# A change to a kernel

A Trainium2 kernel in raw Bass. Each change is traced through the code before it is run; then its result is given, and at the end why.

## The inputs

From the reference program:

~~~python
D_MODEL = 1024
BATCH = 1
SEQ = 2048
DEPTH = 1
DEC_BATCH = 8
DEC_SEQ = 4
PAST_LEN = 16384
PAGE_SIZE = 128
N_META = 16
W_A = D_MODEL // 2
W_B = D_MODEL - W_A
A_HEADS = 8
A_HEAD_DIM = W_A // A_HEADS
CONV_W = 4
RG_C = 8.0
B_HEADS = 4
B_DK = W_B // B_HEADS
B_DV = W_B // B_HEADS
CHUNK = 64
D_FF = 4 * D_MODEL
IN_COLS = 2 * W_A + 4 * W_B
EPS = 1e-6
F_MIN = 1e-30
kernel_name = "hymba_rglru_hgrn2_decoder_step"
_drawn_inputs = setup_inputs
def setup_inputs(seed: int = 0) -> dict:
    key = jax.random.key(seed)
    ks = jax.random.split(key, 24)
    nrm = jax.random.normal
    f32 = jnp.float32
    u_a = jax.random.uniform(ks[13], (DEPTH, W_A), f32, 0.9, 0.999)
    return {
        "x_prompt": nrm(ks[0], (BATCH, SEQ, D_MODEL), f32),
        "x_sample": nrm(ks[1], (DEC_BATCH, DEC_SEQ, D_MODEL), f32),
        "state_rglru_h": 0.5 * nrm(ks[2], (DEPTH, DEC_BATCH, W_A), f32),
        "state_rglru_conv": nrm(ks[3], (DEPTH, DEC_BATCH, CONV_W - 1, W_A), f32),
        "state_hgrn2": 0.3 * nrm(ks[4], (DEPTH, DEC_BATCH, B_HEADS, B_DK, B_DV), f32),
        "meta_tokens": nrm(ks[5], (N_META, D_MODEL), f32),
        "ln_mix": 1.0 + 0.02 * nrm(ks[6], (DEPTH, D_MODEL), f32),
        "w_in": nrm(ks[7], (DEPTH, D_MODEL, IN_COLS), f32) * D_MODEL ** -0.5,
        "conv_w": nrm(ks[8], (DEPTH, CONV_W, W_A), f32) * CONV_W ** -0.5,
        "conv_b": 0.02 * nrm(ks[9], (DEPTH, W_A), f32),
        "w_rg_a": nrm(ks[10], (DEPTH, A_HEADS, A_HEAD_DIM, A_HEAD_DIM), f32) * A_HEAD_DIM ** -0.5,
        "b_rg_a": 0.02 * nrm(ks[11], (DEPTH, A_HEADS, A_HEAD_DIM), f32),
        "w_rg_x": nrm(ks[12], (DEPTH, A_HEADS, A_HEAD_DIM, A_HEAD_DIM), f32) * A_HEAD_DIM ** -0.5,
        "b_rg_x": 0.02 * nrm(ks[14], (DEPTH, A_HEADS, A_HEAD_DIM), f32),
        "rg_lambda": jnp.log(u_a / (1.0 - u_a)),
        "hgrn_lb": 0.5 * nrm(ks[15], (DEPTH, W_B), f32),
        "hgrn_norm": 1.0 + 0.02 * nrm(ks[16], (DEPTH, B_DV), f32),
        "w_out": nrm(ks[17], (DEPTH, D_MODEL, D_MODEL), f32) * D_MODEL ** -0.5,
        "ln_mlp": 1.0 + 0.02 * nrm(ks[18], (DEPTH, D_MODEL), f32),
        "w_up": nrm(ks[19], (DEPTH, D_MODEL, D_FF), f32) * D_MODEL ** -0.5,
        "w_down": nrm(ks[20], (DEPTH, D_FF, D_MODEL), f32) * D_FF ** -0.5,
        "ln_final": 1.0 + 0.02 * nrm(ks[21], (D_MODEL,), f32),
    }
def setup_inputs(seed=0):
    import zlib
    import numpy as np
    out = dict(_drawn_inputs(seed))
    spreads = {}
    factors = {'meta_tokens': 4.618,
     'b_rg_a': 8.0,
     'b_rg_x': 8.0,
     'hgrn_norm': 6.452,
     'ln_mlp': 3.385,
     'ln_final': 2.757}
    for name, (base, spread) in spreads.items():
        noise = np.random.default_rng([zlib.crc32(name.encode()), seed]).standard_normal(out[name].shape)
        drawn = base * np.exp(spread * noise) if base else spread * noise
        out[name] = __import__('jax').numpy.asarray(drawn.astype(out[name].dtype))
    for name, factor in factors.items():
        out[name] = (out[name] * factor).astype(out[name].dtype)
    return out
~~~

## The kernel

This version passes the check below. Parts that the changes do not touch are left out, as marked.

~~~python
from contextlib import ExitStack
import numpy as np
import concourse.bass as bass
from concourse import mybir
F32 = mybir.dt.float32
F32R = mybir.dt.float32r
I32 = mybir.dt.int32
ALU = mybir.AluOpType
ACT = mybir.ActivationFunctionType
P = 128
DM = 1024
KB = DM // P
META, SEQ = 16, 2048
NSEQ, SLEN = 8, 4
NSMP = NSEQ * SLEN
HEADS = 4
# ... lines 17 to 23 left out
GROUPS = 8
PAIRS = 4
PASSES = 3
HALVES = 28
STREAM = GROUPS * HALVES
# ... lines 29 to 39 left out
TH = [1024, META + SEQ - 1024 + NSMP]
# ... lines 41 to 44 left out
TMAX = TH[1]
MW = [328, 352, 360]
# ... lines 47 to 55 left out
NCH = 8
# ... lines 57 to 73 left out
X, Z, Y, V_ = range(4)
# ... lines 75 to 78 left out
RIGHT = {1: 0, 6: 1, 7: 2, 5: 3, 2: 4, 3: 5, 4: 6}
B11, T2, T3, T1, B21, B22, T4 = range(7)
UP_SEQ = [[(i, j) for j in range(2) for i in UP_ORDER],
          [(i, j) for i in UP_ORDER[:4] for j in range(2)] + [(i, j) for j in range(2) for i in UP_ORDER[4:]]]
PAIR_A = ["r22", "q22", "hi5", "r11", "hi2", "q11", "hi0", "hi3", "hi1", "r21", "hi4", "q21", "hi6"]
FRONT_D = ["sZ", "sY", "sV"]
PAIR_D = ["c12", "m12", "r12", "t2", "lo5", "lo2", "t3", "lo0", "lo3", "t1", "c21", "lo1", "lo4", "t6", "lo6"]
def _a_seq(fronts):
    both = [(j, n) for j in range(2) for n in PAIR_A]
    at = 0 if fronts else PAIR_A.index("r21")
# ... lines 89 to 96 left out
def up_no(q, g, i, j):
    return product_no(q, g, UP_SEQ[abreast(q, g)].index((i, j)))
def down_no(q, g, j, i):
    return product_no(q, g, UPS + len(ORDER) * j + ORDER.index(i))
# ... lines 101 to 105 left out
def dve_no(q, g, j, name):
    seq = D_SEQ[abreast(q, g)]
    return len(seq) * (GROUPS * q + g) + seq.index((j, name)) + 1
def half_no(q, g, h):
    return STREAM * q + HALVES * g + h
def half_loads(h):
    at = h % HALVES
    per_group = 10 if h % 4 < 2 else 11
    mine = sum(1 if a < UPS else 2 for a in range(h % 4, at + 1, 4))
    return per_group * (h // HALVES) + mine
def _chain(first, then, *, lag):
    return [(n, k) for kb in range(4 + lag) for n, k in [(f, kb) for f in first] + [(then, kb - lag)] if 0 <= k < 4]
RIGHT_D = []
for _q in range(PASSES):
    _n = lambda *names: list(names) if _q == 0 else [n for n in names if n[0] != "n" or (_q == 1 and n[-1] == "2")]
    _steps = [(n, kb) for n in _n("n11") + ["lo0"] for kb in range(4)]
    if _q:
        _steps += [(n, kb) for n in _n("n12") + ["t3", "lo3"] for kb in range(4)]
    else:
        _steps += _chain(["n12", "t3"], "lo3", lag=1)
    _steps += _chain(_n("n22") + ["t2"], "lo2", lag=1)
    _steps += _chain(["lo5", "t1"], "lo1", lag=1)
    _steps += [(n, kb) for n in _n("n21") + ["lo4"] for kb in range(4)]
# ... lines 129 to 134 stand in the diff
    return len(RIGHT_A) * q + RIGHT_A.index((name, kb)) + 1
def unit_no(p, blk, t):
    if p == 0 and blk < FIRST_BLOCKS:
        return FIRST_BLOCKS * t + blk
    return p * UNITS0 + blk * NT[p] + t
def out_no(p, m, t):
    return p * UNITS0 + OUT0 * NT[p] + OUT_UNITS[p].index((m, t))
# ... lines 142 to 237 left out
    at, n = {}, 0
# ... lines 239 to 251 left out
def build(nc, ins, outs):
    (xT, wall, par_d, wra_d, wrx_d, h0_d, cs_d, ss_d, ident_d, mask_d, smask_d) = ins
    (y_d, hp_d, cp_d, sp_d, hs_d, csn_d, ssn_d) = outs
    kept_hi = nc.dram_tensor("kept_hi", [MLP0, P, DM], F32, kind="Internal").ap()
    kept_lo = nc.dram_tensor("kept_lo", [MLP0, P, DM], F32, kind="Internal").ap()
# ... lines 257 to 262 stand in the diff
            return stack.enter_context(nc.sbuf_tensor(name, shape, dt))
        def sem(name):
            return ctx.enter_context(nc.semaphore(name))
# ... lines 266 to 268 left out
        with ExitStack() as rounded:
            dense_ = sb("dense", [P, 2 * KB * TMAX], F32R, stack=rounded)
        dense_f = sb("dense_f", [P, 2 * KB * TMAX])
        xy = sb("xy", [P, KB, TMAX])
# ... lines 273 to 325 left out
        with ExitStack() as rounded:
            right_ = sb("right", [P, 48 * MW[2]], F32R, stack=rounded)
        right_f = sb("right_f", [P, 48 * MW[2]])
# ... lines 329 to 343 left out
        summed = [sem(f"summed{g}") for g in range(GROUPS)]
        copied = [sem(f"copied{g}") for g in range(GROUPS)]
# ... lines 346 to 383 left out
        q_spread = sem("q_spread")
        y_hi = sem("y_hi")
        y_ready = sem("y_ready")
# ... lines 387 to 392 stand in the diff
        left_normed = sem("left_normed")
        left_kept = sem("left_kept")
        next_normed = sem("next_normed")
# ... lines 396 to 398 left out
        product_done = sem("product_done")
        product_read = sem("product_read")
        basis = sem("basis")
# ... lines 402 to 421 left out
        def up_source(g, i, j):
            b0, e = blocks_of(g)
# ... lines 424 to 428 left out
        def down_source(g, j, i):
            b0, e = blocks_of(g)
# ... lines 431 to 437 left out
        def sum_sources(g):
            b0, e = blocks_of(g)
# ... lines 440 to 451 left out
        def unused_half(eng, h):
            if h < 4 or STREAM <= h < STREAM + 4:
                eng.wait_ge(unit_done, out_no(h // STREAM, KB - 2 + h % 4 // 2, 2) + 1)
# ... lines 455 to 457 left out
            eng.wait_ge(product_done, product_no(q, g, at if at < UPS else UPS + 2 * (at - UPS) + 1))
# ... lines 459 to 465 left out
        def acc(q, b, t):
# ... lines 467 to 470 left out
            return xy[:, b, c0:c0 + w]
        def quadrants(q, j):
            return acc(q, j, 0), acc(q, j, 1), acc(q, j + PAIRS, 0), acc(q, j + PAIRS, 1)
        def raw(q, half, t, kb):
            w = MW[q]
            if q == 2:
                return acc(2, 4 * half + kb, t)
            if q == 0:
                if (half, t) == (0, 0):
                    return right_f[:, (48 + kb) * w:(49 + kb) * w]
                if (half, t) == (0, 1):
                    return xy[:, kb, LEFT:LEFT + w]
                at = (40 if t == 0 else 44) + kb
                return dense_f[:, at * w:(at + 1) * w]
            c = [MW[1], MW[1] + MW[2]]
            if t == 1:
                return xy[:, kb, c[half]:c[half] + w]
            return xy[:, 4 + 2 * half + kb // 2, c[kb % 2]:c[kb % 2] + w]
        def right(q, i, kb):
            w = MW[q]
            if i == T4:
# ... lines 492 to 497 stand in the diff
            return dense_[:, at * w:(at + 1) * w], dense_[:, (14 + at) * w:(15 + at) * w]
        def hb(q, i):
            w = MW[q]
            if q == 0:
                return dense_f[:, (36 + i) * w:(37 + i) * w]
            return hb_late[:, i * w:(i + 1) * w]
        def f_square(q, n):
# ... lines 505 to 511 left out
            return dense_f[:, at:at + w]
# ... lines 513 to 550 left out
        def _(sync):
            def load(n):
                sync.dma_start(w_st[:, n % 2, :], wall[n]).then_inc(w_in[n % 2], 16)
            def load_half(h):
# ... lines 555 to 563 left out
                for d in range(2):
                    j, i = divmod(2 * (at - UPS) + d, len(ORDER))
# ... lines 566 to 573 left out
            def load_small(p):
# ... lines 575 to 581 left out
                    return
                for g in range(3):
                    sync.dma_start(smask[NSMP * g:NSMP * (g + 1), :], smask_d[TAIL:T8, :]).then_inc(smp_in, 16)
                sync.dma_start(h0[:, :, :], h0_d).then_inc(smp_in, 16)
# ... lines 586 to 591 stand in the diff
            load(1)
            for b in range(1, KB, 2):
                load_x0(1, b)
            sync.dma_start(ident[:, :], ident_d).then_inc(const_in, 16)
# ... lines 596 to 606 left out
            for h in range(4, STREAM):
                sync.wait_ge(w_ready, MLP0 + h - 3)
                load_half(h)
                for g in range(EARLY_SUMS, GROUPS):
                    n = h - 2 * HALVES * (g - EARLY_SUMS) - 6
                    if n % 2 == 0 and 0 <= n < 16:
                        sum_copy(sync, g, n // 2)
            sync.wait_ge(product_done, product_no(0, GROUPS - 1, UPS - 1))
# ... lines 615 to 618 left out
            for b in range(KB):
                sync.wait_ge(y_out, b + 1)
                sync.dma_start(y_d[b, :, META:LEFT], xy[:, b, META:LEFT]).then_inc(stored, 16)
# ... lines 622 to 636 left out
            for n, b in enumerate(OUT_ORDER):
                sync.wait_ge(y_ready, y_no(1, NT[1] - 1, n))
                sync.dma_start(xy[:, b, 0:TH[1]], xT[b, :, TH[0]:TH[0] + TH[1]]).then_inc(x_in[b], 16)
            sync.wait_ge(unit_done, out_no(1, 0, 0) + 1)
            for h in range(STREAM, 3 * STREAM):
# ... lines 642 to 647 stand in the diff
                    n += 1
                    sync.wait_ge(y_out, n)
                    c0 = mlp_cols(2, t)
                    sync.dma_start(y_d[b, :, TH[0] + c0:TH[0] + c0 + MW[2]], acc(2, b, t)).then_inc(stored, 16)
        @block.gpsimd
        def _(pool):
# ... lines 654 to 658 left out
            def split(n):
                slot = n % 2
                pool.wait_ge(w_split, n + 1)
                pool.tensor_tensor(w_lo[:, slot, :], w_st[:, slot, :], w_hi[:, slot, :].bitcast(F32),
                                   ALU.subtract).then_inc(w_ready, 1)
            def split_half(h):
                pool.wait_ge(w_split, MLP0 + h + 1)
                pool.tensor_tensor(w_place(w_lo, h), w_place(w_st, h), w_place(w_hi, h).bitcast(F32),
                                   ALU.subtract).then_inc(w_ready, 1)
# ... lines 668 to 670 left out
            def sum_low(g):
                pool.wait_ge(copied[g], 16 * 8)
                for sums, w, a1, a2 in sum_sources(g):
                    pool.dma_start(flat(sums[g, 0]), a2[:, w:2 * w], accum_op=ALU.add).then_inc(summed[g], 16)
                    pool.dma_start(flat(sums[g, 2]), a2[:, 0:w], accum_op=ALU.add).then_inc(summed[g], 16)
# ... lines 676 to 706 left out
            def add_input_square(b):
# ... lines 708 to 711 left out
                pool.tensor_tensor(rs[:, 0:th], rs[:, 0:th] if b > 1 else sq[0][:, 0:th], sq[b % 2][:, 0:th],
                                   ALU.add).then_inc(x_acc, 1)
# ... lines 714 to 716 left out
            pool.wait_ge(w_ready, MLP0 + STREAM)
# ... lines 718 to 721 left out
            pool.wait_ge(product_done, down_no(0, GROUPS - 1, PAIRS - 1, ORDER[2]))
# ... lines 723 to 725 left out
            pool.wait_ge(product_done, down_no(0, GROUPS - 1, PAIRS - 1, ORDER[-1]))
            reload(1, 1)
            for b in squares:
                add_input_square(b)
            for n in range(2, MLP0):
                consumed(pool, 1, n - 2)
                reload(n, n % 2)
            for h in range(STREAM, 3 * STREAM):
                split_half(h)
        @block.tensor
        def _(pe):
            def weights(p, blk):
                if p and blk < MLP0:
                    pe.wait_ge(w_again[blk % 2], 32 * (blk // 2 + 1))
                else:
                    pe.wait_ge(w_ready, blk + 1)
            def products(u, slot, hi, lo, c0, n, korder, js, ready=None, count=None):
                ps = bank[u % 4][:, 0:n]
                for j in js:
# ... lines 745 to 748 left out
                    xh, xl = hi[:, kb, c0:c0 + n], lo[:, kb, c0:c0 + n]
# ... lines 750 to 754 left out
            def halves(half):
                return range(4 * half, 4 * half + 4)
# ... lines 757 to 775 left out
            def last_sum(t):
                n = (15, 14)[t]
                if t:
                    pe.wait_ge(f_sum, final_no(2, PAIRS - 1, 1))
# ... lines 780 to 793 left out
            def piece(p, name, i):
                a = AUX.get((p, name, i))
                n = 4 * p + i
                if name == "RS":
                    pe.wait_ge(consts, 5)
                    pe.wait_ge(x_acc, acc_no(p, i, KB - 1))
                    if p:
                        pe.wait_ge(product_read, take_no(0, GROUPS - 1, PAIRS - 1, 4))
# ... lines 802 to 943 left out
            for p in range(2):
                nt = NT[p]
                if p:
                    pe.wait_ge(product_read, take_no(0, GROUPS - 1, PAIRS - 2, 4))
# ... lines 948 to 988 left out
                def up_product(q, g, k):
# ... lines 990 to 998 left out
                    elif g or q == 2:
                        last = {X: 2, Z: 4, Y: 3, V_: 6}[b]
                        pe.wait_ge(product_read, take_no(q if g else 1, (g - 1) % GROUPS, j + 2, last))
# ... lines 1002 to 1005 left out
                        drained(pe, {X: a - 1, Z: a, Y: a + 1, V_: a + 2}[b])
                    if q == 2 and g == LATE + 1 and j and i in (6, 7):
                        pe.wait_ge(n_root, 1 if i == 6 else 2)
# ... lines 1009 to 1015 stand in the diff
                    mm.then_inc(product_done, 1)
                def down_product(q, g, d, kbs):
                    j, n = divmod(d, len(ORDER))
# ... lines 1019 to 1023 left out
                    elif i in OPENS:
                        if j >= 2:
                            pe.wait_ge(product_read, take_no(q, g, j - 2, {X: 2, Z: 4, Y: 3, V_: 6}[b]))
                        elif b == X:
                            pe.wait_ge(h_act, act_no(q, g, j, "hi0"))
                        else:
                            pe.wait_ge(h_dve, dve_no(q, g, j, {Z: "lo6", Y: "t1", V_: "t6"}[b]))
# ... lines 1031 to 1034 left out
                    for kb in kbs:
                        if j == 0:
                            pe.wait_ge(h_dve, dve_no(q, g, kb, f"lo{RIGHT[i]}"))
                        mm = three(ps, h, QW * (d % 2) + P * kb, *operand(q, RIGHT[i], kb), kb == 0 and i in OPENS,
                                   kb == 1 and i not in (1, 5, 7))
                    if 1 in kbs:
                        mm.then_inc(product_done, 1)
# ... lines 1042 to 1061 left out
        def _(act):
            def fn(out, in_, func, **kw):
                return nc.scalar.activation(out, in_, func, **kw)
            act.dma_start(par[:, :], par_d).then_inc(par_in, 16)
            def round_weights(n):
# ... lines 1067 to 1070 left out
                fn(w_hi[:, n % 2, :], w_st[:, n % 2, :], ACT.Copy).then_inc(w_split, 1)
            def round_half(h):
# ... lines 1073 to 1076 left out
                fn(w_place(w_hi, h), w_place(w_st, h), ACT.Copy).then_inc(w_split, 1)
            def load_x(p, dst, b):
                x0 = TH[0] * p
                act.dma_start(dst[:, b, 0:TH[p]], xT[b, :, x0:x0 + TH[p]]).then_inc(x_in[b], 16)
# ... lines 1081 to 1083 left out
            def first_square(t, b):
# ... lines 1085 to 1088 left out
                fn(sq[b % 2][:, c0:c0 + w], xs[:, b, c0:c0 + w], ACT.Square).then_inc(x_sq, 1)
            def input_square(p, b):
# ... lines 1091 to 1093 left out
                fn(sq[b % 2][:, 0:TH[p]], xs[:, b, 0:TH[p]], ACT.Square).then_inc(x_sq, 1)
            def thrice(dst, src, done):
                shape = [P, 3, NSMP]
                fn(dst[:, :].rearrange("p (o s) -> p o s", o=3),
                   src[:, NP[1]:TH[1]].rearrange("p (o s) -> p o s", o=1).broadcast_to(shape), ACT.Copy).then_inc(done, 1)
# ... lines 1099 to 1103 left out
            def turn(p, t, ns):
                c0, w = KEPT[p][t]
                act.wait_ge(unit_done, unit_no(p, OUT0 - 1, t) + 1)
                for n in ns:
# ... lines 1108 to 1113 left out
                    fn(a_hi[:, b, c0:c0 + w], xy[:, b, c0:c0 + w], ACT.Copy).then_inc(y_hi, 1)
            def final_square(q, j, i):
# ... lines 1116 to 1118 left out
                if q < 2:
                    act.wait_ge(unmixed, 2 * (PAIRS * q + j + 1))
                else:
                    act.wait_ge(product_read, take_no(q, GROUPS - 1, j, (6, 2, 3, 4)[i]))
# ... lines 1123 to 1126 left out
                fn(f_square(q, n), acc(q, b + j, t), ACT.Square).then_inc(f_sq, 1)
# ... lines 1128 to 1137 left out
            def piece(p, name, i):
# ... lines 1139 to 1184 left out
                elif name in ("VT", "KT"):
# ... lines 1186 to 1204 left out
                    for s, (c, m) in enumerate(chunk_sets(p)):
# ... lines 1206 to 1212 left out
                        if name == "VT" and i == 0:
                            act.wait_ge(w_ready, MLP0 + STREAM)
                        if name == "VT" and i > 0:
                            act.wait_ge(s_step, s_at(p, i - 1, "vm"))
                        fn(vs if name == "VT" else ks, aux[(a + s) % 4][0:3 * NSMP, P:2 * P],
                           ACT.Copy).then_inc(stack_hi, 1)
# ... lines 1219 to 1239 left out
                elif name in ("GATE", "GATE2"):
# ... lines 1241 to 1256 left out
                    fn(ta[:, 0:TH[p]], ta[:, 0:TH[p]], ACT.Tanh, scale=sp[:, 2, i:i + 1]).then_inc(rg_act, 1)
                elif name == "GS":
                    act.wait_ge(rg_step, rg_at(p, i, "v"))
                    fn(ea[:, 0:TH[p]], ea[:, 0:TH[p]], ACT.Sqrt, scale=-1.0).then_inc(rg_act, 1)
            def unit_fn(p, it, blk, t):
                u = unit_no(p, blk, t)
                c0, w = unit_cols(p, blk, t)
                kind = blk - 5 * it if it < HEADS else None
                if kind in (G, Q):
# ... lines 1266 to 1278 left out
                    fn(tmp[:, t % 2, 0:w], src, ACT.Sigmoid).then_inc(act_fn, 1)
                elif kind == F:
# ... lines 1281 to 1284 left out
                    fn(f[:, c0:c0 + w], f[:, c0:c0 + w], ACT.Sigmoid).then_inc(act_fn, 1)
                elif kind == V and p and t == NT[1] - 1:
                    if it == 0:
                        act.wait_ge(w_ready, MLP0 + STREAM)
                    evacuated(act, u)
                    thrice(v3, v, v_thrice)
                elif kind is None:
                    evacuated(act, u)
                    fn(ge[:, c0:c0 + w], ge[:, c0:c0 + w], ACT.Gelu_apprx_tanh).then_inc(act_fn, 1)
            round_weights(0)
            act.wait_ge(par_in, 16)
            for p in range(2):
# ... lines 1297 to 1320 left out
                for it, blk, t, half, pieces in schedule(p):
# ... lines 1322 to 1336 left out
                    if ("RS", len(RS_TILES[p]) - 1) in pieces:
                        started = True
                        if p == 0:
                            act.wait_ge(prep, 3)
                            fn(sp[:, 0, :], sp[:, 0, :], ACT.Exp, scale=-1.0).then_inc(prep_act, 1)
                            fn(lbv[:, 0, :], lbv[:, 0, :], ACT.Exp).then_inc(prep_act, 1)
# ... lines 1343 to 1361 left out
                if p == 0:
                    for n, b in enumerate(OUT_ORDER):
                        act.wait_ge(y_ready, y_no(p, NT[p] - 1, n))
                        load_x(p, xy, b)
# ... lines 1366 to 1370 left out
                def right_high(q, name, kb):
                    i = int(name[2])
                    half, t = {B11: (0, 0), T1: (0, 0), T3: (0, 1), T2: (1, 1), B22: (1, 1), B21: (1, 0), T4: (1, 0)}[i]
                    need = {B11: "n11", T1: "t3", T3: "t2", T2: "t1", B22: "n22", B21: "n21", T4: "t6"}[i]
                    if need in ("n11", "n21", "n22"):
                        if need in [n_ for n_, _ in RIGHT_D[q]]:
# ... lines 1377 to 1383 stand in the diff
                    if g == 0 and q < 2:
                        act.wait_ge(b_sum, sum_no(q, KB - 1, 2))
                    fn(tmp[:, j, 0:MW[q]], group_bank(q, j, X)[:, 0:MW[q]], ACT.Copy, scale=-1.0).then_inc(h_act, 1)
                def step(out, in_, func, **kw):
                    fn(out, in_, func, **kw).then_inc(h_act, 1)
# ... lines 1389 to 1392 left out
                def middle(q, g, j):
# ... lines 1394 to 1399 left out
                    step(operand(q, B22, j)[0], h22, ACT.Copy, scale=-1.0)
                def first_quarter(q, g, j):
                    h11 = group_bank(q, j, X)[:, 0:MW[q]]
                    act.wait_ge(product_done, up_no(q, g, 2, j))
                    step(h11, h11, ACT.Relu)
                    ripe(q, g, j, "t2")
                    step(operand(q, T3, j)[0], hb(q, 1), ACT.Copy)
# ... lines 1407 to 1409 left out
                def differences(q, g, j):
                    ripe(q, g, j, "t3")
                    step(operand(q, T1, j)[0], group_bank(q, j, Y)[:, 0:MW[q]], ACT.Copy)
                    ripe(q, g, j, "t1")
                    step(operand(q, T2, j)[0], group_bank(q, j, V_)[:, 0:MW[q]], ACT.Copy)
# ... lines 1415 to 1421 left out
                def fourth(q, g, j):
                    ripe(q, g, j, "t6")
                    step(operand(q, T4, j)[0], group_bank(q, j, Z)[:, 0:MW[q]], ACT.Copy)
                def next_half(q, g, at):
# ... lines 1426 to 1431 stand in the diff
                        for part in range(3):
                            act.wait_ge(x1_kept[part], 16 * (4, 2, 2)[part])
                        for b in range(KB):
                            act.dma_start(xy[:, b, LEFT:TH[0]], x1_d[b, :, LEFT:TH[0]]).then_inc(x1_back, 16)
                        return
                    for part in range(3):
                        act.wait_ge(x1_kept[part], 16 * (12, 6, 6)[part])
                    for b in range(KB):
                        act.dma_start(xy[:, b, MW[1]:TH[1]], x1_d[b, :, TH[0] + MW[1]:TH[0] + TH[1]]).then_inc(x1_back, 16)
                def old_raw(half):
                    act.wait_ge(x1_kept[1 + half], 16 * 6)
                    for kb in range(4):
                        act.dma_start(raw(1, half, 0, kb), bn_d[4 * half + kb]).then_inc(old_in[half], 16)
                def right_all(q, name):
                    for kb in range(4):
                        right_high(q, name, kb)
                def rest_of_right(q):
                    if q < 2:
                        right_all(q, "hi3")
# ... lines 1451 to 1457 left out
                    if q == 1:
                        old_raw(1)
                    if q < 2:
# ... lines 1461 to 1478 stand in the diff
                       scale=1.0 / DM).then_inc(n_root, 1)
                def up_stage(q, g):
                    special = abreast(q, g)
# ... lines 1482 to 1514 left out
                def down_stage(q, g):
                    for at in range(UPS + 1, HALVES):
                        next_half(q, g, at)
                        if (q, g) == (0, GROUPS - 1):
                            for b in X_LOADS.get(at, ()):
# ... lines 1520 to 1533 stand in the diff
                            final_squares(2, (at - 19) // 4)
                    if (q, g) == (2, LATE):
                        final_squares(1, PAIRS - 1)
                for n, (m, t) in enumerate(OUT_UNITS[p]):
# ... lines 1538 to 1542 left out
                    if (m, t) == (KB - 2, 2):
                        for h in range(2):
                            round_half(STREAM * p + h)
# ... lines 1546 to 1553 left out
                    fn(dst, xy[:, m, c0:c0 + w], ACT.Square).then_inc(b_act, 1)
                    if t > 1 - p:
                        part = 0 if m < 4 else 1 if m < 6 else 2
                        act.dma_start(x1_d[m, :, TH[0] * p + c0:TH[0] * p + c0 + w],
                                      xy[:, m, c0:c0 + w]).then_inc(x1_kept[part], 16)
# ... lines 1559 to 1572 left out
                if p:
                    act.wait_ge(unit_done, out_no(1, KB - 1, 2) + 1)
                    for b in range(KB):
                        act.dma_start(x_old[:, b, :], x1_d[b, :, LEFT:TH[0]]).then_inc(old_in[2], 16)
                for part in ((0,), (1, 2))[p]:
                    for g in range(GROUPS):
# ... lines 1579 to 1582 left out
                        if part == 0 and g == 5:
                            act.wait_ge(left_normed, KB)
                            for b in range(KB):
                                act.dma_start(bn_d[b], xy[:, b, LEFT:TH[0]]).then_inc(left_kept, 16)
# ... lines 1587 to 1593 left out
                        if g == GROUPS - 1 and part == 0:
                            act.wait_ge(product_done, product_no(0, GROUPS - 1, UPS - 1))
                        down_stage(part, g)
                    if part == 0:
                        for b in range(KB):
                            if b < 4:
                                act.wait_ge(product_done, down_no(0, GROUPS - 1, PAIRS - 1, ORDER[3 + b]))
# ... lines 1601 to 1608 left out
        def _(dve):
# ... lines 1610 to 1634 left out
            def add_square(p, t, b, c0, w):
# ... lines 1636 to 1641 left out
                tt(r_, r_ if b > 1 else sq[0][:, c0:c0 + w], z, ALU.add).then_inc(x_acc, 1)
            def add_first_square(t, b):
                add_square(0, t, b, *TILES[0][t])
            def merge(p, head, lv):
# ... lines 1646 to 1648 left out
                left, right = fv[:, :, 0, x - 1:x], fv[:, :, 1, x - 1:x]
                shape = [P, n // (2 * x), x]
                tt(qv[:, :, 1, :], qv[:, :, 1, :], left.broadcast_to(shape), ALU.mult)
                tt(kv[:, :, 0, :], kv[:, :, 0, :], right.broadcast_to(shape), ALU.mult).then_inc(level, 1)
                dve.wait_ge(level, 8 * head + lv + 1)
                tt(right, right, left, ALU.mult).then_inc(spread, 1)
# ... lines 1655 to 1677 left out
            def stack_rest(dst, g, a):
                r_ = slice(NSMP * g, NSMP * (g + 1))
                tt(dst[r_, :], aux[a % 4][r_, P:2 * P], dst[r_, :].bitcast(F32), ALU.subtract).then_inc(aux_free[a % 4], 1)
            def turn(p, t, ns):
                c0, w = KEPT[p][t]
                for n in ns:
                    b = OUT_ORDER[n]
                    dve.wait_ge(y_hi, y_no(p, t, n))
                    tt(a_lo[:, b, c0:c0 + w], xy[:, b, c0:c0 + w], a_hi[:, b, c0:c0 + w].bitcast(F32),
                       ALU.subtract).then_inc(y_ready, 1)
            def rest_of_x(p, t, bs=range(KB)):
                c0, w = TILES[p][t]
                for b in bs:
                    dve.wait_ge(x_hi, tile_no(p, t, b))
                    stt(a_lo[:, b, c0:c0 + w], xs[:, b, c0:c0 + w], col("ln_mix", b),
                        a_hi[:, b, c0:c0 + w].bitcast(F32), ALU.mult, ALU.subtract).then_inc(x_ready, 1)
            def piece(p, name, i):
# ... lines 1695 to 1735 left out
                elif name == "U":
# ... lines 1737 to 1740 left out
                    last = NCH + p
# ... lines 1742 to 1756 left out
                    if p:
# ... lines 1758 to 1763 left out
                        for s in range(2):
                            tt(tmp[:, s, :], tmp[:, s, :], aux[(a + 2 + s) % 4][:, :], ALU.add).then_inc(
# ... lines 1766 to 1820 left out
            def read_out(p, it, blk, t):
                u = unit_no(p, blk, t)
                c0, w = unit_cols(p, blk, t)
                kind = blk - 5 * it if it < HEADS else None
# ... lines 1825 to 1847 left out
            def finish_unit(p, it, blk, t):
                c0, w = unit_cols(p, blk, t)
                kind = blk - 5 * it if it < HEADS else None
# ... lines 1851 to 1860 left out
                elif kind == F:
# ... lines 1862 to 1864 left out
                    ts(fc, fc, lbv[:, 1, it:it + 1], lbv[:, 0, it:it + 1], ALU.mult, ALU.add).then_inc(post_half, 1)
# ... lines 1866 to 1913 left out
            def weight_rest(n):
# ... lines 1915 to 1917 left out
                tt(w_lo[:, n % 2, :], w_st[:, n % 2, :], w_hi[:, n % 2, :].bitcast(F32),
                   ALU.subtract).then_inc(w_ready, 1)
            for p in range(2):
# ... lines 1921 to 1939 left out
                if p:
                    dve.wait_ge(w_ready, MLP0 + STREAM)
# ... lines 1942 to 2006 left out
                def normed(q, name, kb):
                    half, t = int(name[1]) - 1, int(name[2]) - 1
                    c0, w = OUT_TILES[p][t if q == 0 else 0]
                    out = raw(q, half, t, kb)
                    stt(out, xy[:, 4 * half + kb, c0:c0 + w], col("ln_mlp", 4 * half + kb), rs[:, c0:c0 + w],
                        ALU.mult, ALU.mult).then_inc(r_dve, 1)
                def right_own(q, name, kb):
                    dve.wait_ge(r_dve, rd_no(q, name, kb))
# ... lines 2015 to 2021 stand in the diff
                    else:
                        ins = tt(lo, raw(q, half, t, kb), hi.bitcast(F32), ALU.subtract)
                    ins.then_inc(r_dve, 1)
                def right_diff(q, name, kb):
                    r11, r12, r21, r22 = (raw(q, half, t, kb) for half in range(2) for t in range(2))
                    if name == "t3":
                        if q < 2:
                            right_own(q, "n12", kb)
                        ins = tt(r11, r11, r12, ALU.subtract)
                    elif name == "t2":
                        if q < 2:
                            right_own(q, "n22", kb)
                        right_own(q, "t3", kb)
                        ins = tt(r12, r22, r12, ALU.subtract)
                    elif name == "t1":
                        right_own(q, "lo5", kb)
                        ins = stt(r22, r22, -1.0, r11, ALU.mult, ALU.subtract)
                    else:
                        right_own(q, "t1", kb)
                        ins = tt(r21, r21, r22, ALU.add)
                    ins.then_inc(r_dve, 1)
                def right_step(q, name, kb):
                    if name[0] == "n":
                        normed(q, name, kb)
                    elif name[0] == "l":
                        right_low(q, name, kb)
                    else:
                        right_diff(q, name, kb)
                def right_steps(q, first, last):
                    i0, i1 = RIGHT_D[q].index(first), RIGHT_D[q].index(last)
                    for name, kb in RIGHT_D[q][i0:i1 + 1]:
                        right_step(q, name, kb)
# ... lines 2054 to 2056 left out
                for n, (m, t) in enumerate(OUT_UNITS[p]):
# ... lines 2058 to 2062 left out
                    tt(x, x, bank[u % 4][:, 0:w], ALU.add).then_inc(bank_free[u % 4], 1)
                    bu = 3 * KB * p + n
                    if m:
# ... lines 2066 to 2069 left out
                        tt(r_, r_, tmp[:, bu % 2, 0:w], ALU.add).then_inc(b_sum, 1)
# ... lines 2071 to 2077 left out
                        right_steps(1, ("lo0", 0), ("lo0", 3))
# ... lines 2079 to 2087 left out
                def low(q, i, j, src, sign=None):
                    hi, lo = operand(q, i, j)
# ... lines 2090 to 2092 left out
                def gather(q, g, j, i):
                    s_ = tmp[:, j, 0:MW[q]]
                    dve.wait_ge(product_done, up_no(q, g, i, j))
# ... lines 2096 to 2100 left out
                def quarters(q, g, j):
# ... lines 2102 to 2104 left out
                    s_ = tmp[:, j, 0:w]
                    dve.wait_ge(product_done, up_no(q, g, 3, j))
# ... lines 2107 to 2127 left out
                    dve.wait_ge(product_done, up_no(q, g, 4, j))
# ... lines 2129 to 2142 left out
                def take(q, g, j, i):
                    x11, x12, x21, x22 = quadrants(q, j)
# ... lines 2145 to 2151 left out
                    dve.wait_ge(product_done, down_no(q, g, j, i))
                    tt(dst, dst, group_bank(q, j % 2, BANK[i])[:, 0:MW[q]], op).then_inc(product_read, 1)
                def unmix(q, j):
                    x11, x12, x21, x22 = quadrants(q, j)
                    dve.wait_ge(product_read, take_no(q, GROUPS - 1, j, 4))
                    tt(x12, x12, x22, ALU.subtract).then_inc(unmixed, 1)
                    tt(x21, x21, x22, ALU.add).then_inc(unmixed, 1)
                def takes(q, g, j):
                    x11, x12, x21, x22 = quadrants(q, j)
                    next_x = (q, g, j) == (0, GROUPS - 1, PAIRS - 1)
# ... lines 2162 to 2165 left out
                    if q == 2 and g == GROUPS - 1:
                        n = 2 * (PAIRS * q + j)
                        dve.wait_ge(product_read, take_no(q, g, j, 6))
                        tt(x12, x12, x22, ALU.subtract).then_inc(unmixed, 1)
                        tt(x21, x21, x22, ALU.add).then_inc(unmixed, 1)
# ... lines 2171 to 2176 left out
                        if next_x:
                            rest_of_x(1, 0, [b])
                        take(q, g, j, i)
                    if next_x:
# ... lines 2181 to 2195 stand in the diff
                        dve.wait_ge(x1_kept[0], 16 * 4)
                        right_steps(0, ("n12", 0), ("lo3", 3))
                        dve.wait_ge(unit_done, out_no(0, KB - 1, 2) + 1)
                        right_steps(0, ("n22", 0), ("lo2", 3))
                        invert_rows(2)
                    elif q == 1:
                        right_steps(1, ("lo3", 0), ("lo3", 3))
# ... lines 2203 to 2217 stand in the diff
                    to_basis(q)
                    quarters(q, 0, 1)
                def up_stage(q, g):
                    for j in range(2):
# ... lines 2222 to 2224 left out
                def left_norm(b):
                    dve.wait_ge(x1_back, 16 * KB)
                    y = xy[:, b, LEFT:TH[0]]
                    stt(y, y, col("ln_mlp", b), rs[:, LEFT:TH[0]], ALU.mult, ALU.mult).then_inc(left_normed, 1)
                def next_norm(n):
                    b, t = n // 2, n % 2
                    dve.wait_ge(x1_back, 16 * 2 * KB)
                    c0, w = OUT_TILES[1][1 + t]
                    y = xy[:, b, c0:c0 + w]
                    stt(y, y, col("ln_mlp", b), rs[:, c0:c0 + w], ALU.mult, ALU.mult).then_inc(next_normed, 1)
# ... lines 2235 to 2243 left out
                def down_stage(q, g):
                    for j in range(PAIRS):
                        takes(q, g, j)
                        if (q, g, j) == (0, GROUPS - 1, 2):
                            for b in range(1, 1 + DVE_SQUARES):
# ... lines 2249 to 2265 stand in the diff
                            for i in range(4):
                                add_final(1, 4 * j + i)
                        elif (q, g) == (2, LATE + 1):
                            for i in range(4):
                                middle_out(4 * j + i)
                        elif (q, g) == (2, GROUPS - 1) and j:
                            for i in range(4):
                                add_final(2, 4 * (j - 1) + i)
                for part in ((0,), (1, 2))[p]:
                    first_group(part)
                    down_stage(part, 0)
                    for g in range(1, GROUPS):
# ... lines 2278 to 2297 left out
def _weight_blocks(w_in, w_out, w_up, w_down):
    def blk(w, r0, c0):
        return w[r0:r0 + DM, c0:c0 + P].reshape(KB, P, P).transpose(1, 0, 2).reshape(P, DM)
    half = DM // 2
# ... lines 2302 to 2375 left out
~~~

## The check

Each version is built for the chip and then run in the instruction-level simulator with its race detector on. The run must end, and the outputs must be finite and agree with the reference within bounds. A version can fail by a data race, a semaphore race, a deadlock, NaN or inf, wrong values, a read of memory that it has not written, or a refusal by the build. The simulator fills memory that was never written with NaN and refuses most reads of bytes that still belong to an earlier tile.

## Change 1, to the kernel above

~~~diff
--- before.py
+++ after.py
@@ -129,6 +129,17 @@
     _steps += _chain(["t6"], "lo6", lag=1)
     RIGHT_D.append(_steps)
 RIGHT_A = [(n, kb) for n in ("hi0", "hi3", "hi2", "hi5", "hi1", "hi4", "hi6") for kb in range(4)]
+def _ahead():
+    diff = {"3": "t3", "2": "t2", "1": "t1", "6": "t6"}
+    return [[("lo" + n[2], kb) for n, kb in RIGHT_A[2 * i:2 * i + 2]]
+            + [(diff[n[2]], kb) for n, kb in RIGHT_A[2 * i + 2:2 * i + 4] if n[2] in diff]
+            for i in range(len(RIGHT_A) // 2)]
+AHEAD = _ahead()
+AHEAD_G = 3
+RIGHT_D[2] = [s_ for steps in AHEAD for s_ in steps]
+STORE_AT = [23, 26, 30, 33]
+LOAD_AT = [(0, 17), (3, 21), (2, 25), (1, 29), (5, 33), (4, 37), (6, 39)]
+BACK_AT = {0: 0, 2: 4, 4: 1, 6: 5, 8: 2, 10: 6, 11: 3, 13: 7}
 def rd_no(q, name, kb):
     return sum(len(s_) for s_ in RIGHT_D[:q]) + RIGHT_D[q].index((name, kb)) + 1
 def ra_no(q, name, kb):
@@ -257,6 +268,7 @@
     up_sums = nc.dram_tensor("up_sums", [GROUPS, 4, 2, P, HW], F32, kind="Internal").ap()
     down_sums = nc.dram_tensor("down_sums", [GROUPS, 4, PAIRS, P, QW], F32, kind="Internal").ap()
     x1_d = nc.dram_tensor("x1_d", [KB, P, TH[0] + TH[1]], F32, kind="Internal").ap()
+    made_d = nc.dram_tensor("made_d", [7, 2, P, 4 * MW[2]], F32, kind="Internal").ap()
     bn_d = nc.dram_tensor("bn_d", [KB, P, MW[1]], F32, kind="Internal").ap()
     with ExitStack() as ctx:
         def sb(name, shape, dt=F32, stack=ctx):
@@ -387,6 +399,8 @@
         b_act = sem("b_act")
         r_act = sem("r_act")
         r_dve = sem("r_dve")
+        made_kept = [sem("made_kept0"), sem("made_kept1")]
+        made_in = [sem(f"made_in{i}") for i in range(7)]
         x1_kept = [sem(f"x1_kept{j}") for j in range(3)]
         x1_back = sem("x1_back")
         old_in = [sem(f"old_in{j}") for j in range(3)]
@@ -492,6 +506,15 @@
                 return dense_[:, kb * w:(kb + 1) * w], dense_[:, (4 + kb) * w:(5 + kb) * w]
             at = 4 * i + kb
             return right_[:, at * w:(at + 1) * w], right_[:, (24 + at) * w:(25 + at) * w]
+        def ahead(n):
+            w = MW[2]
+            at = 36 * MW[1] + 2 * w * (n % 2)
+            return dense_[:, at:at + 2 * w]
+        def target(q, i, kb):
+            if q < 2:
+                return right(q, i, kb)
+            both = ahead(RIGHT_A.index((f"hi{i}", kb)))
+            return both[:, 0:MW[2]], both[:, MW[2]:]
         def operand(q, i, j):
             w = MW[q]
             at = 8 + 2 * i + j
@@ -586,6 +609,35 @@
                 sync.dma_start(spad[:, :, :, 0:TAPS - 1], cs_d).then_inc(smp_in, 16)
             def load_state(i):
                 sync.dma_start(s_smp[:, :, :], ss_d[i]).then_inc(s_load, 16)
+            def keep_ahead(n):
+                name, kb = RIGHT_A[n]
+                w = MW[2]
+                sync.wait_ge(r_dve, rd_no(2, "lo" + name[2], kb))
+                sync.dma_start(made_d[int(name[2])].rearrange("h p c -> p h c")[:, :, w * kb:w * (kb + 1)],
+                               ahead(n).bitcast(F32).rearrange("p (h c) -> p h c", h=2)).then_inc(made_kept[n % 2], 16)
+            def load_ahead(i):
+                w = 4 * MW[2]
+                for s_ in range(2):
+                    sync.wait_ge(made_kept[s_], 16 * (len(RIGHT_A) // 2))
+                if i == T4:
+                    sync.wait_ge(product_done, down_no(1, GROUPS - 1, PAIRS - 1, 1))
+                    places = (dense_f[:, 0:w], dense_f[:, w:2 * w])
+                else:
+                    old = 4 * MW[1]
+                    last = 0
+                    for lo in range(2):
+                        a0 = w * (6 * lo + i)
+                        for i_, set_ in RIGHT.items():
+                            b0 = old * (6 * lo + set_)
+                            b1 = old * 6 if (lo, set_) == (0, T4) else b0 + old
+                            if set_ != T4 and a0 < b1 and b0 < a0 + w:
+                                last = max(last, up_no(1, GROUPS - 1, i_, 1))
+                        if lo == 0 and a0 + w > old * 6:
+                            last = max(last, up_no(1, GROUPS - 1, 1, 1))
+                    sync.wait_ge(product_done, last)
+                    places = (right_f[:, w * i:w * (i + 1)], right_f[:, w * (6 + i):w * (7 + i)])
+                for s_ in range(2):
+                    sync.dma_start(places[s_], made_d[i, s_]).then_inc(made_in[i], 16)
             load(0)
             for b in range(1, KB, 2):
                 load_x0(0, b)
@@ -642,6 +694,14 @@
                 if h >= STREAM + 4:
                     sync.wait_ge(w_ready, MLP0 + h - 3)
                 load_half(h)
+                g, at = divmod(h - STREAM, HALVES)
+                for n in range(len(AHEAD)):
+                    if h - STREAM == HALVES * (AHEAD_G + n // PAIRS) + STORE_AT[n % PAIRS]:
+                        keep_ahead(2 * n)
+                        keep_ahead(2 * n + 1)
+                for i, after in LOAD_AT:
+                    if h - STREAM == HALVES * (GROUPS - 1) + after:
+                        load_ahead(i)
             n = KB + 2 * KB
             for t in (1, 0):
                 for b in range(KB):
@@ -1009,7 +1069,9 @@
                     half_split(h)
                     ps = group_bank(q, j, b)[:, 0:MW[q]]
                     for kb in range(4):
-                        if g == 0 and j == 0:
+                        if g == 0 and j == 0 and q == 2:
+                            pe.wait_ge(made_in[RIGHT[i]], 32)
+                        elif g == 0 and j == 0:
                             pe.wait_ge(r_dve, rd_no(q, f"lo{RIGHT[i]}", kb))
                         mm = three(ps, h, P * kb, *right(q, RIGHT[i], kb), kb == 0 and i in OPENS,
                                    kb == 3 and i not in (1, 5, 7))
@@ -1377,7 +1439,11 @@
                             act.wait_ge(r_dve, rd_no(q, need, kb))
                     else:
                         act.wait_ge(r_dve, rd_no(q, need, kb))
-                    fn(right(q, i, kb)[0], raw(q, half, t, kb), ACT.Copy,
+                    if q == 2:
+                        n = RIGHT_A.index((name, kb))
+                        if n >= 2:
+                            act.wait_ge(made_kept[n % 2], 16 * (n // 2))
+                    fn(target(q, i, kb)[0], raw(q, half, t, kb), ACT.Copy,
                        scale=-1.0 if i == B22 else 1.0).then_inc(r_act, 1)
                 def front(q, g, j):
                     act.wait_ge(product_done, up_no(q, g, 1, j))
@@ -1426,6 +1492,12 @@
                     h = half_no(q, g, at) + 4
                     if h < (3 * STREAM if q else STREAM):
                         round_half(h)
+                    if (q, g) == (1, GROUPS - 1) and at in BACK_AT:
+                        b = BACK_AT[at]
+                        if at == 0:
+                            act.wait_ge(r_dve, rd_no(2, "lo6", 3))
+                        act.dma_start(xy[:, b, MW[1]:TH[1]],
+                                      x1_d[b, :, TH[0] + MW[1]:TH[0] + TH[1]]).then_inc(x1_back, 16)
                 def back_x1(q):
                     act.wait_ge(r_dve, rd_no(q, "lo6", 3))
                     if q == 0:
@@ -1461,18 +1533,19 @@
                         right_all(q, "hi2")
                     next_half(q, 0, 2)
                     next_half(q, 0, 3)
-                    right_all(q, "hi5")
-                    right_all(q, "hi1")
+                    if q < 2:
+                        right_all(q, "hi5")
+                        right_all(q, "hi1")
                     next_half(q, 0, 4)
                     next_half(q, 0, 5)
                     if q == 1:
                         act.wait_ge(old_in[1], 16 * 4)
-                    right_all(q, "hi4")
+                    if q < 2:
+                        right_all(q, "hi4")
                     next_half(q, 0, 6)
                     next_half(q, 0, 7)
-                    right_all(q, "hi6")
-                    if q == 2:
-                        back_x1(2)
+                    if q < 2:
+                        right_all(q, "hi6")
                 def middle_root(t):
                     act.wait_ge(n_sum, t + 1)
                     fn(f_total(1, t), group_bank(2, 1, (V_, Y)[t])[:, 0:MW[1]], ACT.Sqrt, bias=eps[:, 0:1],
@@ -1520,14 +1593,13 @@
                                 load_x(1, xs, b)
                             if at in X_SQUARES:
                                 input_square(1, X_SQUARES[at])
-                        if (q, g) == (1, GROUPS - 1):
-                            if at == 16:
+                        if q == 1 and AHEAD_G <= g < AHEAD_G + 4 and at in (17, 20, 24, 27):
+                            n = PAIRS * (g - AHEAD_G) + (17, 20, 24, 27).index(at)
+                            if n == 0:
                                 act.wait_ge(next_normed, 2 * KB)
-                                right_all(2, "hi0")
-                            elif at == 20:
-                                right_all(2, "hi3")
-                            elif at == 24:
-                                right_all(2, "hi2")
+                            if n < len(AHEAD):
+                                for name, kb in RIGHT_A[2 * n:2 * n + 2]:
+                                    right_high(2, name, kb)
                         elif (q, g) == (2, LATE) and at in (18, 22, 25):
                             final_squares(1, (at - 18) // 3)
                         elif (q, g) == (2, GROUPS - 1) and at in (19, 23, 27):
@@ -2015,7 +2087,7 @@
                 def right_low(q, name, kb):
                     i = int(name[2])
                     half, t = {B11: (0, 0), T1: (0, 0), T3: (0, 1), T2: (1, 1), B22: (1, 1), B21: (1, 0), T4: (1, 0)}[i]
-                    hi, lo = right(q, i, kb)
+                    hi, lo = target(q, i, kb)
                     dve.wait_ge(r_act, ra_no(q, f"hi{i}", kb))
                     if i == B22:
                         ins = stt(lo, raw(q, half, t, kb), -1.0, hi.bitcast(F32), ALU.mult, ALU.subtract)
@@ -2181,15 +2253,16 @@
                         rest_of_x(1, 0, range(3, KB))
                     if q == 0 and g == GROUPS - 1:
                         unmix(q, j)
+                def basis_pair(q, j):
+                    x11, x12, x21, x22 = quadrants(q, j)
+                    tt(x12, x12, x22, ALU.add)
+                    tt(x21, x21, x22, ALU.subtract).then_inc(basis, 1)
                 def to_basis(q):
                     if q == 1:
                         dve.wait_ge(old_in[2], 16 * KB)
-                    elif q == 2:
-                        dve.wait_ge(x1_back, 16 * 3 * KB)
-                    for j in range(PAIRS):
-                        x11, x12, x21, x22 = quadrants(q, j)
-                        tt(x12, x12, x22, ALU.add)
-                        tt(x21, x21, x22, ALU.subtract).then_inc(basis, 1)
+                    if q < 2:
+                        for j in range(PAIRS):
+                            basis_pair(q, j)
                     dve.wait_ge(basis, PAIRS * (q + 1))
                 def first_group(q):
                     if q == 0:
@@ -2203,15 +2276,17 @@
                         right_steps(1, ("n22", 0), ("lo2", 3))
                         for t in range(1, 3):
                             invert_rows(t)
-                    right_steps(q, ("lo5", 0), ("lo1", 3))
+                    if q < 2:
+                        right_steps(q, ("lo5", 0), ("lo1", 3))
                     if q == 0:
                         right_steps(0, ("n21", 0), ("lo4", 3))
-                    else:
+                    elif q == 1:
                         right_steps(q, ("lo4", 0), ("lo4", 3))
                     for i in (5, 7):
                         for j in range(2):
                             gather(q, 0, j, i)
-                    right_steps(q, ("t6", 0), ("lo6", 3))
+                    if q < 2:
+                        right_steps(q, ("t6", 0), ("lo6", 3))
                     for j in range(2):
                         gather(q, 0, j, 6)
                     quarters(q, 0, 0)
@@ -2249,17 +2324,19 @@
                                 add_square(1, 0, b, 0, TH[1])
                         if q == 0 and g in (2, 3):
                             left_norm(4 * (g - 2) + j)
-                        elif q == 1 and 2 <= g < 6:
-                            next_norm(4 * (g - 2) + j)
+                        elif q == 1 and g in (1, 2):
+                            for n in range(2):
+                                next_norm(KB * (g - 1) + 2 * j + n)
+                        elif q == 1 and AHEAD_G <= g < AHEAD_G + 4:
+                            n = PAIRS * (g - AHEAD_G) + j
+                            if n == 0:
+                                dve.wait_ge(next_normed, 2 * KB)
+                            if n < len(AHEAD):
+                                for name, kb in AHEAD[n]:
+                                    right_step(2, name, kb)
                         elif (q, g) == (1, GROUPS - 1):
-                            if j == 0:
-                                dve.wait_ge(next_normed, 2 * KB)
-                                right_steps(2, ("lo0", 0), ("lo0", 3))
-                                right_steps(2, ("t3", 0), ("t3", 3))
-                            elif j == 1:
-                                right_steps(2, ("lo3", 0), ("lo3", 3))
-                            elif j == 2:
-                                right_steps(2, ("t2", 0), ("lo2", 3))
+                            dve.wait_ge(x1_back, 16 * 3 * KB)
+                            basis_pair(2, j)
                         elif (q, g) == (2, 0):
                             unmix(1, j)
                         elif (q, g) == (2, LATE):
~~~

### Trace

1. Diff in order.
 - Module level: `AHEAD`, `AHEAD_G = 3`, a replaced `RIGHT_D[2]`, `STORE_AT`, `LOAD_AT`, `BACK_AT`.
 - DRAM `made_d` [7,2,128,1440]; nine semaphores `made_kept[2]`, `made_in[7]`.
 - `ahead(n)`, two slots in `dense_`, and `target`.
 - Sync: `keep_ahead`, `load_ahead`, and their calls in the weight stream.
 - PE: pass 2, group 0 waits `made_in` instead of `r_dve`.
 - ACT: slot wait in `right_high`, reloads of `xy` from `next_half`, no right work in pass 2, right work in pass 1 groups 3 to 6.
 - DVE: `target` in `right_low`, `basis_pair` split out, `next_norm` moved to groups 1 and 2, AHEAD steps in groups 3 to 6, basis of pass 2 in group 7.

2. Does `r_dve` numbering follow execution? `RIGHT_A` has 28 entries, so AHEAD has 14 lists. [0]: lo0 kb0,1. [1]: lo0 kb2,3, t3 kb0,1. [2]: lo3 kb0,1, t3 kb2,3. [3]: lo3 kb2,3, t2 kb0,1. [4]: lo2 kb0,1, t2 kb2,3. [5]: lo2. [6]: lo5 kb0,1. [7]: lo5 kb2,3, t1 kb0,1. [8]: lo1, t1. [9]: lo1. [10]: lo4. [11]: lo4, t6. [12]: lo6, t6. [13]: lo6. DVE runs exactly these in order, and `RIGHT_D[2]` is their concatenation, 44 steps. `rd_no` agrees.

3. Does a difference overwrite a value still needed? t3 writes r11 after lo0 of the same kb, and lo0 waited for hi0. t2 writes r12 after t3 read it (`right_own(q, "t3", kb)`). t1 writes r22 after t2 read it and after lo5. t6 writes r21 after lo4, with t1 waited. ACT's hi3, hi2, hi1 and hi6 wait t3, t2, t1 and t6, each made in the preceding list. The recurrence is intact.

4. Slots of `ahead`: starts 36*352 = 12672 and 13392, end 14112, inside 16*1072 = 17152. Pass 1 operands end at (14+21+1)*352 = 12672, so they only touch. Pass 2's last low operand covers 12600..12960 and overlaps slot 0, but PE needs `made_in`, which needs all stores on `made_kept`; the pass 2 operand follows PE products, so it is ordered. Where `x_old` and `hb_late` lie is in left-out lines.

5. Slot reuse: ACT waits `made_kept[n % 2]` at 16*(n//2). For n=2 that is 16, for n=27 it is 208. Store n is issued only after lo n, so exactly n//2 earlier stores can have counted. The Trainium skill's DMA page warns that two DMAs in flight on one semaphore can fill each other's count; here only one per slot is in flight. For `made_in[i]` both DMAs are waited by the full 32, which leaves no partial count.

6. Layout: a slot is 720 wide, seen as p,h=2,c=360, and goes to `made_d[i]` as p,h,c at 360*kb. The load reads `made_d[i, s_]`, [128,1440], to 1440*i and 1440*(6+i). `right(2, i, kb)` reads (4i+kb)*360 and (24+4i+kb)*360. They match; the last ends at 17280 = 48*360.

7. Do the loads overwrite pass 1's right sets early? Pass 1 strides 1408. For i=0: hi 0..1440 meets sets 0 and 1; lo 8640..10080 meets lo sets 0 and 1; both are in `last`. For i=5: hi 7200..8640 crosses 8448 into lo set 0, and the extra `if lo == 0 and a0 + w > old * 6` adds up product 1. T4 writes dense 0..2880; pass 1 T4 ends at 2816 and operand set 0, j=0 starts there. Down product 1 of pair 3 is the last reader of set 0, and the wait names it. Pass 2 operands start at 8*360 = 2880. No gap remains.

8. Can sync block the stream for ever? Store n=0 follows load 23 of group 3. It needs DVE's takes of j=0, products d=0..6, halves 14..17, all loaded, and ACT at 17, which rounds half 21. Store n=1 follows load 26; DVE j=1 needs half 20 and ACT at 20, which rounds 24. ACT at 24 rounds 28 and needs store 1, issued before load 28. ACT at 27 rounds 31 and needs store 2, after load 30. Store 3, after load 33, needs half 27. Down products of j=3 need takes of j=1, which come before AHEAD[n] of j=1. No cycle. Last store: n=13, group 6, load 26.

9. The loads: after load 17 of group 7, the wait is for up products, halves at most 13. Positions 29, 33, 37, 39 are pass 2 halves 1, 5, 9, 11. Load of half 11 needs half 7 ready, hence half 3 consumed. T4 is the last set in the right-hand order, first met at half 6 or later; set 4 (position 9) needs only half 1 consumed. No cycle appears, `UP_ORDER` itself being left out.

10. `xy` reload: `at == 0` in group 7 waits r_dve for lo6 kb3, done in group 6. That lo follows every ACT and DVE read of the raw columns 352..1072. All eight blocks are in `BACK_AT` at keys 0..13, in the up stage, before DVE's down stage wait `x1_back >= 16 * 3 * KB`. The x1_kept waits that went with `back_x1(2)` were met by ACT in `back_x1(1)` with the same 12, 6, 6.

11. Basis: four `basis_pair(2, j)` raise `basis` to 12, and `to_basis(2)` waits 12. Pass 1 accumulators are x_old and xy 0..352, so disjoint from 352..1072. The pass 2 takes follow.

12. `next_norm` now: g=1 gives 0..7, g=2 gives 8..15. It waits 16*2*KB on `x1_back`, fed by `back_x1(1)`. Does ACT issue that before DVE's group 1 down stage is needed? The call lies in left-out lines. If it came at group 2, takes of group 1 would stop and all would hang; the printed lines show nothing of that kind. `rs` for those columns is inverted in `first_group(1)`, before. Third increments of `x1_back` come after all norms, so its 2*KB wait cannot be met by them.

13. PE's pass 2 wait is only for j=0; j=1 uses the same set later in either sequence. The `dense_f`/`right_f` DMA targets are fp32 aliases of the same width. No SBUF is added.

14. Forecast: no fault follows from the printed lines. The riskiest new access is the DMA of pass 2 sets over pass 1's right sets, closed by `sync.wait_ge(product_done, last)`. Residual doubt lies in the place of the `back_x1(1)` call and in the aliases in `dense`.

Verdict before the run: it passes the check (chance of passing: 79 in 100).

### Result

The version read memory that it had not written, or went out of bounds.

~~~text
RuntimeError: Attempt to read data for sbuf tensor right (id: 60) accessed memory that's potentially conflicting with
  - right_f (line 275, 
~~~

## Trying a fix

The message, cut after `right_f (line 275, `, says that a read through `right` met bytes that belong to `right_f`. The two tensors lie over one another. Before the change, `right_high` and `right_low` wrote the sets through `right_`, and the PE read them through `right_`. Now `load_ahead` fills 1440*i and 1440*(6+i) through `right_f`, while `right(2, i, kb)` still reads `right_` in `up_product`. The DMA therefore hands the bytes to the other name, and the wait on `made_in` at 32 cannot change that. The line `places = (right_f...` set it off. The T4 line has the same slip: written through `dense_f`, read through `dense_`. A repair has to write under the name that is read. A bitcast to `F32` keeps the DMA free of a cast, and `keep_ahead` already reads its slot so.

~~~diff
--- before.py
+++ after.py
@@ -622,5 +622,5 @@
                 if i == T4:
                     sync.wait_ge(product_done, down_no(1, GROUPS - 1, PAIRS - 1, 1))
-                    places = (dense_f[:, 0:w], dense_f[:, w:2 * w])
+                    places = (dense_[:, 0:w].bitcast(F32), dense_[:, w:2 * w].bitcast(F32))
                 else:
                     old = 4 * MW[1]
@@ -636,5 +636,6 @@
                             last = max(last, up_no(1, GROUPS - 1, 1, 1))
                     sync.wait_ge(product_done, last)
-                    places = (right_f[:, w * i:w * (i + 1)], right_f[:, w * (6 + i):w * (7 + i)])
+                    places = (right_[:, w * i:w * (i + 1)].bitcast(F32),
+                              right_[:, w * (6 + i):w * (7 + i)].bitcast(F32))
                 for s_ in range(2):
                     sync.dma_start(places[s_], made_d[i, s_]).then_inc(made_in[i], 16)
~~~

The loads now claim the bytes for `right` and `dense`, the names through which the PE reads all seven sets. Ranges, order and counts stay as they were, so no wait changes. The new risk is the build's view of an `F32` write into an `F32R` tensor, for which the printed kernel shows only reads through a bitcast. A race in pass 2, hidden so far by the early stop, could also show. Chance of passing: 72 in 100.

The patched version passed the check.

The run confirms that writing under the names the PE reads satisfies the check, and that the build takes the `F32` views of the two `F32R` tensors as destinations of these DMAs from the internal `made_d`. The patch only quiets the check: source, bytes, queue and waits are as before (not run on a chip). It gives up no overlap and no part of the change. No run tested the `dense_` line alone, so its need is not proven.

## Why change 1 failed

The simulator refuses most reads of bytes that still belong to another tensor, and it refused this one. The message names `right` as the tensor read and `right_f` as the one in conflict, and the patch that passed changes only the names under which the loads write. Until the change, ACT and DVE wrote the right sets through the same function that PE reads. On a chip the failing loads should deliver the same values: `keep_ahead` stores bytes already written as F32R, a plain copy keeps them, and the full 32 means they landed. So only the checker objects.

The trace in hindsight. Step 13 went wrong: "The `dense_f`/`right_f` DMA targets are fp32 aliases of the same width." It noticed the alias and took equal width as enough, without asking under which name PE reads. Step 6 compared only offsets; its arithmetic is right, but the names differ. Step 14 carried the error on with "no fault follows from the printed lines": it treated the DMA over the right sets as closed by `sync.wait_ge(product_done, last)`, which settles the order and not the name, and it kept its doubt about aliases for `dense` alone.

The printed code showed it. `right` returns `right_[...]`, and `right_` and `right_f` are separate allocations. The raw tiles that `raw` places in `right_f` are written and read under that one name, and `keep_ahead` uses `ahead(n).bitcast(F32)`, a view of `dense_`, not the alias.

Step 12's doubt about `x1_back` did not show: the patched version keeps that code and passed.

To carry over. When a change replaces the writer of a buffer that has two overlaid allocations, check that the new write and every later read use the same tensor name. If that name is float32r and the writer is a DMA from a float32 internal DRAM tensor that holds bytes already written as float32r, as `made_d` does here, write through a float32 view of it, or check that the queue may cast.
